# A change to a kernel

A Trainium2 kernel in raw Bass. Each change is traced through the code before it is run; then its result is given, and at the end why.

## The inputs

From the reference program:

~~~python
D_MODEL = 2048
BATCH = 1
SEQ = 512
DEPTH = 1
N_MEM = 256
N_MIXERS = 2
EXPAND = 2
INNER = EXPAND * D_MODEL
XA_HEADS = 4
XA_WIDTH = INNER // 4
XA_DIM = XA_WIDTH // XA_HEADS
MIX_WIDTH = INNER - XA_WIDTH
DN_HEAD_DIM = 128
DN_V_HEADS = MIX_WIDTH // DN_HEAD_DIM
DN_QK_HEADS = DN_V_HEADS // 2
DN_QK_WIDTH = DN_QK_HEADS * DN_HEAD_DIM
DN_CONV = 4
DN_CHUNK = 64
DN_MIX_COLS = 2 * DN_QK_WIDTH + MIX_WIDTH + 2 * DN_V_HEADS
DN_PROJ = DN_MIX_COLS + XA_WIDTH + INNER
SB_HEAD_DIM = 128
SB_HEADS = MIX_WIDTH // SB_HEAD_DIM
SB_BLOCK = 128
SB_MIX_COLS = 3 * MIX_WIDTH
SB_PROJ = SB_MIX_COLS + XA_WIDTH + INNER
EPS = 1e-6
PE_DIM = 256
MIX_WIDTH_2 = D_MODEL
ML_WIDTH = MIX_WIDTH_2 // 2
ML_HEADS = 4
ML_DV = ML_WIDTH // ML_HEADS
ML_DQK = ML_DV // 2
ML_QK = ML_HEADS * ML_DQK
ML_CONV = 4
ML_CHUNK = 64
HG_WIDTH = MIX_WIDTH_2 - ML_WIDTH
HG_EXPAND = 128
HG_HEADS = HG_WIDTH // HG_EXPAND
HG_DV = HG_WIDTH // HG_HEADS
HG_FDIM = HG_HEADS * HG_EXPAND
HG_CHUNK = 64
def setup_inputs(seed=0):
    out = dict(first_inputs(seed))
    for name, value in second_inputs(seed + 1).items():
        if name != "x":
            out[name + "_2"] = value
    return out
def setup_inputs(seed=0):
    import zlib
    import numpy as np
    out = dict(_drawn_inputs(seed))
    spreads = {}
    factors = {'norm_g': 3.185,
     'mem_norm_g': 8.0,
     'xa_q_norm_g': 8.0,
     'xa_k_norm_g': 8.0,
     'dn_out_norm_g': 20.991,
     'conv_b_2': 40.007,
     'ml_b_i_2': 64.0,
     'ml_norm_w_2': 49.296,
     'hg_norm_w_2': 28.896,
     'pe_norm_w_2': 200.0,
     'norm_w_2': 3.724,
     'hg_lb_2': 5.308,
     'p_2': 7.054,
     'w_pg_2': 8.0,
     'w_pe_2': 7.05}
    for name, (base, spread) in spreads.items():
        noise = np.random.default_rng([zlib.crc32(name.encode()), seed]).standard_normal(out[name].shape)
        drawn = base * np.exp(spread * noise) if base else spread * noise
        out[name] = __import__('jax').numpy.asarray(drawn.astype(out[name].dtype))
    for name, factor in factors.items():
        out[name] = (out[name] * factor).astype(out[name].dtype)
    return out
~~~

## The kernel

This version passes the check below. Parts that the changes do not touch are left out, as marked.

~~~python
from contextlib import ExitStack
import numpy as np
import concourse.bass as bass
from concourse import mybir
F32 = mybir.dt.float32
F32R = mybir.dt.float32r
U32 = mybir.dt.uint32
ALU = mybir.AluOpType
ACT = mybir.ActivationFunctionType
AX = mybir.AxisListType
P = 128
T = 512
D = 2048
KT = D // P
NB = T // P
M = 256
EPS = 1e-6
QKH = 12
VH = 2 * QKH
XH = 4
MLH = 4
HGH = 8
LEVELS = 7
W_MEM = 0
W_AB = 2 * (XH * 256) // P
W_XA = W_AB + 1
W_DN = W_XA + 4 * XH
W_OUT = W_DN + 6 * QKH
W_GATE = W_OUT + 2 * KT
W_ML = W_GATE + 1
W_HG = W_ML + 8 * MLH
W_OUT2 = W_HG + 4 * HGH
W_PE = W_OUT2 + KT
W_PG = W_PE + 2
W_END = W_PG + KT
_o = [0]
def _cols(n):
    _o[0] += n
    return _o[0] - n
C_NORM, C_MEMN = _cols(KT), _cols(KT)
C_XQ, C_XK = _cols(2), _cols(2)
C_DNOUT = _cols(1)
C_ALOG, C_DT = _cols(1), _cols(1)
C_DNCONV = _cols(QKH * 16)
C_NORM2 = _cols(KT)
C_IFB = _cols(1)
C_ML = _cols(MLH * 12)
C_HGL = _cols(2 * HGH)
C_HGN = _cols(HGH)
C_PEN, C_FIN = _cols(KT), _cols(KT)
NPAR = _o[0]
class Steps:
    def __init__(self, eng, sem, pad):
        self.eng, self.sem, self.pad = eng, sem, pad
        self.start, self.loop, self.k, self.last = 0, 0, 0, None
    def did(self, ins, sem=None, value=None):
        if sem is None:
            self.k += 1
            sem, value = self.sem, self.start + self.loop + self.k
        ins.then_inc(sem, 1)
        self.last = (sem, value)
    def wait(self):
        if self.last is not None:
            self.eng.wait_ge(*self.last)
    def settle(self):
        self.eng.sem_inc(self.pad, 1)
    def enter(self, i, per):
        self.start, self.k, self.per, self.last = self.start + self.k, 0, per, None
        self.loop = i * per
        if self.start > 0:
            self.last = (self.sem, self.start + self.loop)
    def leave(self, trips):
        assert self.k == self.per, ("steps in a trip", self.k)
        self.start, self.loop, self.k = self.start + trips * self.per, 0, 0
def tile_at(base, c, i=0, per=0):
    return (base + c) % 2, (base + c) // 2 + (per // 2) * i
def interleave(tiles, steps):
    parts = [("gemm", c, k) for c in range(tiles) for k in range(KT)]
    whole = sum(x[-1] for x in steps)
    order, done, due = [], 0, 0
    for n, part in enumerate(parts):
        while done < len(steps) and due * len(parts) <= n * whole:
            order.append(steps[done])
            due += steps[done][-1]
            done += 1
        order.append(part)
        if part[2] == KT - 1:
            order.append(("evict", part[1]))
    return order + steps[done:]
EARLY = 6
DN_STEPS = ([("qk_norm", 17), ("natural", 6), ("transposed", 5)]
            + [(s, l, g) for l in range(1, LEVELS) for s, g in (("half", 2.5), ("whole", 5))]
            + [(s, n, g) for n in range(NB) for s, g in (("rest", 2), ("update", 1.5), ("output", 2))]
            + [("head_out", 3)])
ML_STEPS = [("ml_scores", 30), ("ml_sums", 30), ("ml_out", 40)]
HG_STEPS = ([("hg_prep", 17), ("hg_diagonal", 3)] + [("hg_level", l, 4) for l in range(LEVELS)]
            + [("hg_state", 4), ("hg_mix", 3), ("hg_out", 4)])
ML_VECTOR_STEPS = 24
HG_VECTOR_STEPS = 26
def build(nc, weights, xT, memT, peT, params, consts, out):
    ctx = ExitStack()
    def sb(name, shape, dt=F32):
        return ctx.enter_context(nc.sbuf_tensor(name, shape, dt))
    def sem(name):
        return ctx.enter_context(nc.semaphore(name))
    with ctx:
# ... lines 107 to 116 left out
        eps = sb("eps", [P, 1])
        nul = sb("nul", [P, 1])
        arena = sb("arena", [P, 21504])
        def at(start, n=T):
            assert start + n <= 21504
            return arena[:, start:start + n]
        def halves(start, n=T):
            return at(start, 2 * n).rearrange("p (a t) -> p a t", a=2)
        stage = at(0, 4 * T).rearrange("p (s t) -> p s t", s=4)
        sqr = halves(2048)
        root, rstd = at(3072), at(3584)
        BASE = 4096
# ... lines 129 to 141 left out
        o_ = BASE
        cv = at(o_, 4 * T).rearrange("p (c t) -> p c t", c=4)
# ... lines 144 to 147 left out
        o_ += 520
        gcb = halves(o_)
        o_ += 1024
        qn, kn = at(o_), at(o_ + T)
        o_ += 1024
        def units(start):
            return at(start, 1024).rearrange("p (a n t) -> p a n t", a=2, n=NB)
        Nm, dT, NmT, X, XT, T1, kd, vn = (units(o_ + 1024 * k) for k in range(8))
        ort, yo = halves(o_), halves(o_ + 5 * 1024)
        o_ += 8 * 1024
        St, rr, uu = (at(o_ + 256 * k, 256).rearrange("p (a t) -> p a t", a=2) for k in range(3))
        o_ += 768
        cb = at(o_, 32).rearrange("p (b q a) -> p b q a", b=NB, q=4)
        cw = at(o_ + 32, 16)
        ke, qd = (at(o_ + 48), kn), (at(o_ + 48 + T), qn)
        assert o_ + 48 + 2 * T <= 20992
        xt = at(BASE, 8192).rearrange("p (k t) -> p k t", k=KT)
        ys = at(BASE + 8192, 8192).rearrange("p (k t) -> p k t", k=KT)
        o_ = BASE
# ... lines 167 to 178 left out
        o_ = BASE
# ... lines 180 to 186 left out
        gemm_ps = [ctx.enter_context(nc.psum_tensor(f"gemm_ps{i}", [P, T], F32)) for i in range(2)]
        bankA, bankB, bankC = (ctx.enter_context(nc.psum_tensor(f"bank{x}", [P, 2, T], F32)) for x in "ABC")
        def quad(bank):
            return bank[:, :, :].rearrange("p a (n t) -> p a n t", n=NB)
        y_dram = nc.dram_tensor("y_scratch", [2 * KT, P, T], F32)
        x2_dram = nc.dram_tensor("x2_scratch", [P, KT, T], F32)
        y2_dram = nc.dram_tensor("y2_scratch", [KT, P, T], F32)
        ml_dram = nc.dram_tensor("ml_scratch", [MLH, 2, T], F32)
        gc_dram = nc.dram_tensor("gc_scratch", [VH, T], F32)
# ... lines 196 to 217 left out
        def gains(c, n=1):
            return par[:, c:c + n]
        def used_before(tile, slot):
            return (tile + 1 - slot) // 2
        FILLS = [W_MEM, W_AB, W_OUT, W_OUT + KT, W_GATE, W_OUT2, W_PE, W_PG]
        CUT_AT = [0, KT, 2 * KT, 3 * KT, 4 * KT, 5 * KT, 6 * KT, 6 * KT + 2]
        GAINED = {0: 0, 1: 1, 4: 2, 7: 3}
        @block.sync
        def _(sp):
            for w in range(2):
                sp.dma_start(w_raw[:, w, :, :], weights[w]).then_inc(raw_loaded[w], 16)
            with sp.Fori(0, (W_END + 1) // 2 - 1) as i:
                for w in range(2):
                    sp.wait_ge(cut[w], i + 1)
                    sp.dma_start(w_raw[:, w, :, :], weights[bass.ds(2 * i + 2 + w, 1)].rearrange(
                        "a p k c -> p (a k) c")).then_inc(raw_loaded[w], 16)
            for w in range(2):
                sp.wait_ge(raw_loaded[w], 16 * ((W_END + 1) // 2))
        @block.gpsimd
        def _(pool):
            def low_tile(w, n):
                pool.wait_ge(s[f"mem_hi{w}"], n + 1)
                pool.tensor_tensor(w_lo[:, w, :, :], w_raw[:, w, :, :], w_hi[:, w, :, :].bitcast(F32),
                                   ALU.subtract).then_inc(cut[w], 1)
            def cut_tile(w, n, i):
                pool.wait_ge(raw_loaded[w], 16 * n + 16)
                if True:
                    pool.wait_ge(gemm_done[w], n)
                pool.tensor_tensor(w_hi[:, w, :, :].rearrange("p k c -> p (k c)"),
                                   w_raw[:, w, :, :].rearrange("p k c -> p (k c)"),
                                   nul[:, 0:1].to_broadcast([P, KT * P]), ALU.add).then_inc(pool_step, 1)
                pool.wait_ge(pool_step, 2 * i + w + 1)
                pool.tensor_tensor(w_lo[:, w, :, :], w_raw[:, w, :, :], w_hi[:, w, :, :].bitcast(F32),
                                   ALU.subtract).then_inc(cut[w], 1)
# ... lines 252 to 259 left out
        def _(pe):
# ... lines 261 to 275 left out
            def square_sums(q, width=T):
                for k in range(KT):
                    pe.wait_ge(s["squared"], KT * q + k + 1)
                    pe.matmul(bankA[:, 0, 0:width], ones, sqr[:, k % 2, 0:width], start=(k == 0),
                              stop=(k == KT - 1)).then_inc(s["sq_summed"], 1)
# ... lines 281 to 343 left out
            def dn_mix(step, j):
                if step[0] == "qk_norm":
                    for a in range(2):
                        pe.wait_ge(s["dq_sq"], 2 * j + a + 1)
                        pe.matmul(bankA[:, a, :], ones, sqr[:, a, :], start=True, stop=True).then_inc(s["dq_sum"], 1)
                elif step[0] == "natural":
                    pe.wait_ge(s["dq_norm"], 2 * j + 2)
                    for n in range(NB):
                        last = pe.transpose(bankB[:, 0, n * P:n * P + P], kn[:, n * P:n * P + P], ident)
                    last.then_inc(s["nat"], 1)
                    for a in range(2):
                        for n in range(NB):
                            last = pe.transpose(bankC[:, a, n * P:n * P + P], cv[:, 2 + a, n * P:n * P + P], ident)
                    last.then_inc(s["nat_v"], 1)
                    for n in range(NB):
                        b = slice(n * P, n * P + P)
                        pe.matmul(bankA[:, 0, b], kn[:, b], kn[:, b], start=True, stop=True)
                        last = pe.matmul(bankA[:, 1, b], kn[:, b], qn[:, b], start=True, stop=True)
                    last.then_inc(s["pair"], 1)
                elif step[0] == "transposed":
# ... lines 364 to 369 left out
                elif step[0] == "half":
                    pe.wait_ge(s["x_ready"], j + 1)
                    if step[1] > 1:
                        pe.wait_ge(s["lvl"], (LEVELS - 1) * j + step[1] - 1)
                    else:
                        pe.wait_ge(s["nT_sbuf"], j + 1)
# ... lines 376 to 380 left out
                elif step[0] == "whole":
                    pe.wait_ge(s["t1_sbuf"], (LEVELS - 1) * j + step[1])
                    if step[1] == 1:
                        pe.wait_ge(s["kd_ready"], j + 1)
# ... lines 385 to 392 left out
                elif step[0] == "rest":
                    if step[1] > 0:
                        pe.wait_ge(s["s_ready"], 3 * j + step[1])
                        for a in range(2):
                            last = pe.matmul(bankA[:, 0, a * P:a * P + P], ke[a][:, step[1] * P:step[1] * P + P],
# ... lines 398 to 418 left out
                elif step[0] == "head_out":
                    for a in range(2):
                        pe.wait_ge(s["o_sq"], 2 * j + a + 1)
                        pe.matmul(bankB[:, a, :], ones, sqr[:, a, :], start=True, stop=True).then_inc(s["o_sum"], 1)
            def dn_trip(g, j, tiles=True, mix=True):
                for step in interleave(6 if tiles else 0, DN_STEPS if mix else []):
                    if step[0] == "gemm":
                        gemm(W_DN, step[1], step[2], None, g, 6)
                    elif step[0] != "evict":
                        dn_mix(step, j)
# ... lines 429 to 448 left out
            def run_sum(q):
                pe.wait_ge(s["sq_acc"], KT * (q - 1))
                pe.matmul(bankA[:, 0, :], ones, root, start=True, stop=True).then_inc(s["run_summed"], 1)
            pe.wait_ge(s["o_root"], 2 * QKH)
            run_sum(2)
            for k in range(KT):
# ... lines 455 to 460 left out
            def ml_mix(step, j):
# ... lines 462 to 486 left out
                elif step[0] == "ml_out":
# ... lines 488 to 490 left out
                    last.then_inc(s["m_sum"], 1)
            def ml_trip(g, j, tiles=True, mix=True):
                for step in interleave(8 if tiles else 0, ML_STEPS if mix else []):
                    if step[0] == "gemm":
                        gemm(W_ML, step[1], step[2], None, g, 8)
                    elif step[0] != "evict":
                        ml_mix(step, j)
# ... lines 498 to 500 left out
            for step in interleave(4, ML_STEPS):
                if step[0] == "gemm":
                    gemm(W_HG, step[1], step[2])
                elif step[0] != "evict":
                    ml_mix(step, MLH - 1)
            def hg_mix(step, j):
                if step[0] == "hg_prep":
                    pe.wait_ge(s["h_cut"], j + 1)
# ... lines 509 to 514 left out
                elif step[0] == "hg_level":
                    l = step[1]
                    pe.wait_ge(s["h_wr"], LEVELS * j + l + 1)
                    w = (h_w0, h_w1)[l % 2]
                    for n in range(NB):
# ... lines 520 to 533 left out
                elif step[0] == "hg_out":
                    pe.wait_ge(s["h_sr"], j + 1)
                    pe.wait_ge(s["h_pred"], LEVELS * j + LEVELS)
                    for n in range(NB):
                        b = slice(n * P, n * P + P)
# ... lines 539 to 543 left out
                    pe.wait_ge(s["h_osq"], j + 1)
                    pe.matmul(bankC[:, 1, :], ones, sqr[:, 0, :], start=True, stop=True).then_inc(s["h_osum"], 1)
            def hg_trip(g, j, tiles=True, mix=True):
                for step in interleave(4 if tiles else 0, HG_STEPS if mix else []):
                    if step[0] == "gemm":
                        gemm(W_HG, step[1], step[2], None, g, 4)
                    elif step[0] != "evict":
                        hg_mix(step, j)
# ... lines 552 to 597 left out
        def _(v):
            d = Steps(v, dve_step, pad)
            def op(make, *args, sem=None, value=None):
                d.wait()
                d.did(make(*args), sem, value)
            def copy_after(make, *args, sem=None, value=None):
                d.wait()
                d.settle()
                d.did(make(*args), sem, value)
            def scaled(dst, base, c, i=0, per=0, width=T, rows=P):
                slot, n = tile_at(base, c, i, per)
                v.wait_ge(gemm_done[slot], n + 1)
                op(v.tensor_tensor, dst, gemm_ps[slot][0:rows, 0:width], rstd[0:rows, 0:width], ALU.mult,
                   sem=evicted[slot], value=n + 1)
            def reciprocal_root(q, width=T):
                v.wait_ge(s["root_ready"], q + 1)
                op(v.reciprocal, rstd[:, 0:width], root[:, 0:width], sem=s["rstd_ready"], value=q + 1)
# ... lines 615 to 618 left out
                def product(k):
                    op(v.tensor_scalar, stage[:, k % 4, 0:width], src[:, k, :], gains(gain + k), None, ALU.mult,
                       sem=s["staged"], value=KT * GAINED[f] + k + 1)
# ... lines 622 to 724 left out
            def dn_mix(step, j):
                if step[0] == "qk_norm":
                    d.wait()
                    d.settle()
                    d.did(v.tensor_copy(cb, cols[:, :, :, bass.ds(2 * j, 2)] if not isinstance(j, int)
                                        else cols[:, :, :, 2 * j:2 * j + 2]))
                    v.wait_ge(s["gc_loaded"], 16 * j + 16)
                    for a in range(2):
                        for n in range(NB):
                            g_row = gcb[:, a, n * P:n * P + P]
                            op(v.tensor_scalar, dT[:, a, n, :], g_row, cb[:, n, 0, a:a + 1], 0.0,
                               ALU.subtract, ALU.min)
                            op(v.tensor_scalar, Nm[:, a, n, :], g_row, cb[:, n, 0, a:a + 1], 0.0,
                               ALU.subtract, ALU.max,
                               sem=s["diff"] if (a, n) == (1, NB - 1) else None, value=j + 1)
                    for a, (dst, scale) in enumerate(((qn, P ** -0.5), (kn, 1.0))):
                        v.wait_ge(s["dq_root"], 2 * j + a + 1)
                        op(v.reciprocal, T1[:, a, 0:NB, :].rearrange("p n t -> p (n t)"),
                           T1[:, a, 0:NB, :].rearrange("p n t -> p (n t)"))
                        op(v.scalar_tensor_tensor, dst, cv[:, a, :], scale,
                           T1[:, a, 0:NB, :].rearrange("p n t -> p (n t)"), ALU.mult, ALU.mult,
                           sem=s["dq_norm"], value=2 * j + a + 1)
                elif step[0] == "natural":
                    v.wait_ge(s["pair"], j + 1)
                    v.wait_ge(s["expd"], 3 * j + 2)
                    for a in range(2):
                        for n in range(NB):
                            op(v.scalar_tensor_tensor, Nm[:, a, n, :], bankA[:, 0, n * P:n * P + P],
                               cb[:, n, 1, a:a + 1], Nm[:, a, n, :], ALU.mult, ALU.mult,
                               sem=s["n_ready"] if (a, n) == (1, NB - 1) else None, value=j + 1)
                    for a in range(2):
                        op(v.tensor_tensor, dT[:, a, :, :], dT[:, a, :, :], quad(bankA)[:, 1, :, :], ALU.mult)
                elif step[0] == "transposed":
# ... lines 758 to 762 left out
                    v.wait_ge(s["nT_sbuf"], j + 1)
                    copy_after(v.copy_predicated, XT[:, :, :, :].rearrange(flat),
                               lowT[:, 0:1, :].to_broadcast([P, 8, P]), quad(bankC).rearrange(flat),
                               sem=s["x_ready"], value=j + 1)
                    op(v.tensor_tensor, dT[:, :, :, :].rearrange(flat), dT[:, :, :, :].rearrange(flat),
                       incl[:, None, :].to_broadcast([P, 8, P]), ALU.mult)
                    for a in range(2):
                        for n in range(NB):
                            op(v.tensor_scalar, kd[:, a, n, :], bankB[:, 0, n * P:n * P + P],
                               cb[:, n, 2, a:a + 1], None, ALU.mult,
                               sem=s["kd_ready"] if (a, n) == (1, NB - 1) else None, value=j + 1)
                elif step[0] == "half" and step[1] == 2:
                    v.wait_ge(s["expd"], 3 * j + 3)
                    for a in range(2):
                        op(v.tensor_tensor, ke[a], kn, gcb[:, a, :], ALU.mult)
                        op(v.tensor_tensor, qd[a], qn, gcb[:, a, :], ALU.mult)
                elif step[0] == "whole":
                    flat = "p a n t -> p (a n) t"
                    v.wait_ge(s["dd"], (LEVELS - 1) * j + step[1])
                    if step[1] < LEVELS - 1:
                        copy_after(v.copy_predicated, X[:, :, :, :].rearrange(flat),
# ... lines 784 to 807 left out
                            mark = dict(sem=s["s_ready"] if a else None, value=3 * j + n + 1)
# ... lines 809 to 813 left out
                elif step[0] == "head_out":
                    v.wait_ge(s["gate"], 2 * j + 2)
                    for a in range(2):
# ... lines 817 to 820 left out
                        op(v.tensor_tensor, yo[:, a, :], yo[:, a, :], z_g[:, a, :], ALU.mult,
                           sem=s["dy_ready"], value=2 * j + a + 1)
            def dn_trip(g, j, tiles=True, mix=True):
                for step in interleave(6 if tiles else 0, DN_STEPS if mix else []):
                    if step[0] == "evict":
                        dn_evict(step[1], g)
                    elif step[0] != "gemm":
                        dn_mix(step, j)
            op(v.memset, raw[:, 0:3], 0.0)
            dn_trip(0, None, mix=False)
            with v.Fori(0, QKH - 1) as j:
                d.enter(j, DN_VECTOR_STEPS)
                dn_trip(j + 1, j)
            d.leave(QKH - 1)
            def add_tile(dst, base, c, i=0, per=0, q=None):
                slot, n = tile_at(base, c, i, per)
                v.wait_ge(gemm_done[slot], n + 1)
                op(v.tensor_tensor, dst, gemm_ps[slot][:, :], dst, ALU.add, sem=evicted[slot], value=n + 1)
                if q is not None:
                    add_squares(q, c if per == 0 else 2 * i + 2 + c, c)
            def add_squares(q, k, c):
                done = KT * (q - 2) + k + 1
                v.wait_ge(s["sq_run"], done)
                if isinstance(k, int) and k == 0:
                    op(v.tensor_copy, root, sqr[:, c, :], sem=s["sq_acc"], value=done)
                else:
                    op(v.tensor_tensor, root, root, sqr[:, c, :], ALU.add, sem=s["sq_acc"], value=done)
# ... lines 848 to 914 left out
            op(v.memset, m_raw[:, 0:3], 0.0)
            def head_copy(dst, src, at0, i, n):
                d.wait()
                d.settle()
                d.did(v.tensor_copy(dst, src[:, at0 + n * i:at0 + n * i + n] if isinstance(i, int)
                                    else src[:, bass.ds(at0 + n * i, n)]))
# ... lines 921 to 938 left out
            def ml_mix(step, j):
# ... lines 940 to 969 left out
                elif step[0] == "ml_out":
# ... lines 971 to 973 left out
                    for a in range(2):
                        op(v.scalar_tensor_tensor, m_h[:, a, :], m_h[:, a, :], m_gain[:, a:a + 1], m_den,
                           ALU.mult, ALU.mult)
                        op(v.tensor_tensor, m_y[:, a, :], m_h[:, a, :], m_g[:, a, :], ALU.mult,
                           sem=s["m_yr"] if a else None, value=j + 1)
            def ml_trip(g, j, tiles=True, mix=True):
                for step in interleave(8 if tiles else 0, ML_STEPS if mix else []):
                    if step[0] == "evict":
                        ml_evict(step[1], g)
                    elif step[0] != "gemm":
                        ml_mix(step, j)
                if tiles:
                    v.wait_ge(s["m_gate"], g + 1)
                    op(v.tensor_tensor, m_g[:, :, :], m_o[:, :, :], m_z[:, :, :], ALU.mult,
                       sem=s["m_gated"], value=g + 1)
                d.wait()
# ... lines 990 to 994 left out
            def hg_evict(c, g):
                first = isinstance(g, int) and g == 0
                if c == 0 and not first:
                    v.wait_ge(s["h_gs"], g)
                if c == 3 and not first:
                    v.wait_ge(s["h_vT"], g)
                scaled((hg_in, hq_in, hf_in, hi_in)[c], W_HG, c, g, 4)
# ... lines 1002 to 1008 left out
            def by_pair(x, l):
                return x.rearrange("p (b t) -> p b t", t=2 << l)
            blocks = "p (n t) -> p n t"
            def exponents(l, j):
                h = 1 << l
                bv, dv = by_pair(h_b, l), by_pair((h_d, h_d1)[l % 2], l)
                ref = bv[:, :, h - 1:h].to_broadcast([P, T // (2 * h), h])
                op(v.tensor_tensor, dv[:, :, h:2 * h], bv[:, :, h:2 * h], ref, ALU.subtract)
                op(v.tensor_tensor, dv[:, :, 0:h], ref, bv[:, :, 0:h], ALU.subtract,
                   sem=s["h_dr"], value=LEVELS * j + l + 1)
            def merge(l, j):
                v.wait_ge(s["h_pr"], LEVELS * j + l + 1)
                d.wait()
                d.settle()
                d.did(v.copy_predicated(h_a.rearrange(blocks, n=NB), lowT[:, l:l + 1, :].to_broadcast([P, NB, P]),
                                        bankA[:, l % 2, :].rearrange(blocks, n=NB)),
                      s["h_pred"], LEVELS * j + l + 1)
            def hg_mix(step, j):
                if step[0] == "hg_prep":
                    d.wait()
# ... lines 1029 to 1045 left out
                elif step[0] == "hg_level":
# ... lines 1047 to 1052 left out
                    if l + 1 < LEVELS:
                        exponents(l + 1, j)
                    v.wait_ge(s["h_ex"], LEVELS * j + l + 1)
                    op(v.tensor_tensor, by_pair(w, l)[:, :, h:2 * h], by_pair(h_q, l)[:, :, h:2 * h],
                       dv[:, :, h:2 * h], ALU.mult)
# ... lines 1058 to 1078 left out
                elif step[0] == "hg_out":
# ... lines 1080 to 1083 left out
                    op(v.tensor_tensor, h_y, h_rt, h_gate, ALU.mult, sem=s["h_yr"], value=j + 1)
            def hg_trip(g, j, tiles=True, mix=True):
                for step in interleave(4 if tiles else 0, HG_STEPS if mix else []):
                    if step[0] == "evict":
                        hg_evict(step[1], g)
                    elif step[0] != "gemm":
                        hg_mix(step, j)
# ... lines 1091 to 1094 left out
            def low_part(f, k, src):
                v.wait_ge(act_hi, CUT_AT[f] + k + 1)
                op(v.tensor_tensor, a_lo[:, k, :], src, a_hi[:, k, :].bitcast(F32), ALU.subtract,
                   sem=act_lo, value=CUT_AT[f] + k + 1)
# ... lines 1099 to 1130 left out
            def gated(c, base, i=0, per=0):
                slot, n = tile_at(base, c, i, per)
                k = c if per == 0 else 2 * i + 2 + c
                x_, e_ = ((xt[:, k, :], ets[:, k, :]) if isinstance(k, int) else
                          (a[:, bass.ds(k, 1), :].rearrange("p k t -> p (k t)") for a in (xt, ets)))
                v.wait_ge(gemm_done[slot], n + 1)
                op(v.tensor_tensor, stage[:, c, :], gemm_ps[slot][:, :], rstd, ALU.mult, sem=evicted[slot],
                   value=n + 1)
                v.wait_ge(s["sg_out"], k + 1)
                op(v.tensor_tensor, stage[:, c, :], stage[:, c, :], e_, ALU.mult)
                op(v.tensor_tensor, x_, x_, stage[:, c, :], ALU.add, sem=s["x_new"], value=k + 1)
                add_squares(4, k, c)
# ... lines 1143 to 1154 left out
        def _(act):
            d = Steps(act, act_step, pad)
            def op(dst, src, func, sem=None, value=None, **kw):
                d.wait()
                d.did(act.activation(dst, src, func, **kw), sem, value)
# ... lines 1160 to 1180 left out
            act.dma_start(con[:, 0:4, :], consts[:, 0:4, :]).then_inc(const_loaded, 16)
            act.dma_start(con[:, 4:4 + 2 * LEVELS, :], consts[:, 4:4 + 2 * LEVELS, :]).then_inc(const_loaded, 16)
            def high_tile(t):
                w, n = tile_at(W_MEM, t)
                act.wait_ge(raw_loaded[w], 16 * n + 16)
                if n > 0:
                    act.wait_ge(gemm_done[w], n)
                op(w_hi[:, w, :, :], w_raw[:, w, :, :], ACT.Copy, s[f"mem_hi{w}"], n + 1)
# ... lines 1189 to 1225 left out
            for h in range(XH):
                for step in XA_ORDER:
# ... lines 1228 to 1248 left out
                    elif step[0] == "values":
                        act.wait_ge(s["y_ready"], 2 * h + 2)
                        act.dma_start(y_dram[VH + 2 * h:VH + 2 * h + 2].rearrange("a p t -> p a t"),
                                      xy[:, :, :]).then_inc(s["y_stored"], 16)
            def load_decay(j):
                rows = gc_dram[bass.ds(2 * j, 2), :] if not isinstance(j, int) else gc_dram[2 * j:2 * j + 2, :]
                act.dma_start(gcb[:, :, :], rows[None, :, :].to_broadcast([P, 2, T])).then_inc(s["gc_loaded"], 16)
            def gates(g):
                for c in range(2):
                    slot, n = tile_at(W_DN, c, g, 6)
                    act.wait_ge(evicted[slot], n + 1)
                    op(z_g[:, c, :], z_in[:, c, :], ACT.Silu, s["gate"], 2 * g + c + 1)
            def dn_mix(step, j):
                if step[0] == "qk_norm":
                    for a in range(2):
                        op(sqr[:, a, :], cv[:, a, :], ACT.Square, s["dq_sq"], 2 * j + a + 1)
                    for a in range(2):
                        act.wait_ge(s["dq_sum"], 2 * j + a + 1)
                        op(T1[:, a, :, :].rearrange("p n t -> p (n t)"), bankA[:, a, :], ACT.Sqrt, s["dq_root"],
                           2 * j + a + 1, bias=eps[:, :])
                    act.wait_ge(s["diff"], j + 1)
                    op(dT[:, :, :, :], dT[:, :, :, :], ACT.Exp, s["expd"], 3 * j + 1)
                    op(Nm[:, :, :, :], Nm[:, :, :, :], ACT.Exp, s["expd"], 3 * j + 2, scale=-1.0)
                    op(gcb[:, :, :], gcb[:, :, :], ACT.Exp, s["expd"], 3 * j + 3)
                elif step[0] == "natural":
                    act.wait_ge(s["nat_v"], j + 1)
                    for a in range(2):
                        op(vn[:, a, :, :].rearrange("p n t -> p (n t)"), bankC[:, a, :], ACT.Copy, s["vn_sbuf"],
                           2 * j + a + 1)
                elif step[0] == "transposed":
                    act.wait_ge(s["nT"], j + 1)
                    op(NmT[:, :, :, :], quad(bankC), ACT.Copy, s["nT_sbuf"], j + 1)
                elif step[0] == "half":
                    act.wait_ge(s["t1"], (LEVELS - 1) * j + step[1])
                    op(T1[:, :, :, :], quad(bankA), ACT.Copy, s["t1_sbuf"], (LEVELS - 1) * j + step[1])
                elif step[0] == "update":
                    act.wait_ge(s["u"], NB * j + step[1] + 1)
                    op(uu[:, :, :], bankB[:, 0, 0:2 * P].rearrange("p (a t) -> p a t", a=2), ACT.Copy, s["u_sbuf"],
                       NB * j + step[1] + 1)
                elif step[0] == "head_out":
                    act.wait_ge(s["o"], NB * j + NB)
                    for a in range(2):
                        op(sqr[:, a, :], bankC[:, a, :], ACT.Square, s["o_sq"], 2 * j + a + 1)
                    for a in range(2):
                        act.wait_ge(s["o_sum"], 2 * j + a + 1)
                        op(ort[:, a, :], bankB[:, a, :], ACT.Sqrt, s["o_root"], 2 * j + a + 1, bias=eps[:, :],
                           scale=1.0 / P)
                    act.wait_ge(s["dy_ready"], 2 * j + 2)
                    y_rows = y_dram[bass.ds(2 * j, 2)] if not isinstance(j, int) else y_dram[2 * j:2 * j + 2]
                    act.dma_start(y_rows.rearrange("a p t -> p a t"), yo[:, :, :]).then_inc(s["dy_stored"], 16)
            def dn_trip(g, j, tiles=True, mix=True):
                for step in interleave(6 if tiles else 0, DN_STEPS if mix else []):
                    if step[0] == "evict" and step[1] >= 2:
                        act.wait_ge(s["conv"], 4 * g + step[1] - 1)
                        op(cv[:, step[1] - 2, :], cv[:, step[1] - 2, :], ACT.Silu, s["silu"], 4 * g + step[1] - 1)
                    elif step[0] not in ("gemm", "evict"):
                        dn_mix(step, j)
                if tiles:
                    gates(g)
                    load_decay(g)
                if mix:
                    act.wait_ge(s["dy_stored"], 16 * j + 16)
            dn_trip(0, None, mix=False)
            with act.Fori(0, QKH - 1) as j:
                d.enter(j, 0)
                dn_trip(j + 1, j)
            d.leave(QKH - 1)
            def load_early(k):
                act.dma_start(stage[:, k % 4:k % 4 + 2, :], y_dram[k:k + 2].rearrange("a p t -> p a t")).then_inc(
                    s[f"early_y{k // 2 % 2}"], 16)
            for k in range(0, 4, 2):
                load_early(k)
            for w in range(2):
                act.wait_ge(gemm_done[w], used_before(W_OUT, w))
            for step in interleave(EARLY, DN_STEPS):
                if step[0] == "gemm":
                    if step[1] == 0:
# ... lines 1326 to 1332 left out
                elif step[0] != "evict":
                    dn_mix(step, QKH - 1)
                    if step[0] == "natural":
                        act.wait_ge(s["dq_norm"], 2 * QKH)
                        act.wait_ge(s["gate"], 2 * QKH)
                        act.dma_start(xt[:, 0:EARLY, :], xT[:, 0:EARLY, :]).then_inc(s["early_x"], 16)
            act.wait_ge(s["dy_stored"], 16 * QKH)
            act.dma_start(xt[:, EARLY:KT, :], xT[:, EARLY:KT, :]).then_inc(s["src_loaded"], 16)
            act.wait_ge(s["y_stored"], 16 * XH)
            act.dma_start(ys, y_dram[KT:2 * KT].rearrange("a p t -> p a t")).then_inc(s["ys_loaded"], 16)
            act.wait_ge(s["ys_loaded"], 16)
            squares_and_high(None, 3, ys, gain=False)
            def run_square(q, k, c):
                if not isinstance(k, int) or KT * (q - 2) + k >= 2:
                    act.wait_ge(s["sq_acc"], KT * (q - 2) + k - 1)
                src = xt[:, k, :] if isinstance(k, int) else xt[:, bass.ds(k, 1), :].rearrange("p k t -> p (k t)")
                d.wait()
                d.settle()
                d.did(act.activation(sqr[:, c, :], src, ACT.Square), s["sq_run"], KT * (q - 2) + k + 1)
            def run_squares(q, base):
                def one(k, c, slot, n):
                    act.wait_ge(evicted[slot], n + 1)
                    run_square(q, k, c)
                for c in range(2):
                    one(c, c, *tile_at(base, c))
                with act.Fori(0, KT // 2 - 1) as i:
                    d.enter(i, 0)
                    for c in range(2):
                        one(2 * i + 2 + c, c, *tile_at(base + 2, c, i, 2))
                d.leave(KT // 2 - 1)
            def run_root(q):
                act.wait_ge(s["run_summed"], q - 1)
                op(root, bankA[:, 0, :], ACT.Sqrt, s["root_ready"], q + 1, bias=eps[:, :], scale=1.0 / D)
# ... lines 1366 to 1385 left out
            def ml_mix(step, j):
# ... lines 1387 to 1395 left out
                elif step[0] == "ml_out":
# ... lines 1397 to 1402 left out
                    act.dma_start(y_rows.rearrange("a p t -> p a t"), m_y[:, :, :]).then_inc(s["m_yst"], 16)
            def ml_trip(g, j, tiles=True, mix=True):
                for step in interleave(8 if tiles else 0, ML_STEPS if mix else []):
                    if step[0] == "evict" and step[1] in (4, 5):
# ... lines 1407 to 1428 left out
            act.wait_ge(s["m_yst"], 16 * MLH)
            def hg_mix(step, j):
                if step[0] == "hg_prep":
                    slot, n = tile_at(W_HG, 2, j, 4)
# ... lines 1433 to 1439 left out
                elif step[0] == "hg_level":
                    act.wait_ge(s["h_dr"], LEVELS * j + step[1] + 1)
                    x = (h_d, h_d1)[step[1] % 2]
                    op(x, x, ACT.Exp, s["h_ex"], LEVELS * j + step[1] + 1)
# ... lines 1444 to 1450 left out
                elif step[0] == "hg_out":
# ... lines 1452 to 1457 left out
                    act.dma_start(y_row.rearrange("a p t -> p (a t)"), h_y).then_inc(s["h_yst"], 16)
            def hg_trip(g, j, tiles=True, mix=True):
                for step in interleave(4 if tiles else 0, HG_STEPS if mix else []):
                    if step[0] not in ("gemm", "evict"):
                        hg_mix(step, j)
                if tiles:
                    slot, n = tile_at(W_HG, 0, g, 4)
                    act.wait_ge(evicted[slot], n + 1)
                    op(h_gate, hg_in, ACT.Silu, s["h_gs"], g + 1)
                if mix:
                    act.wait_ge(s["h_yst"], 16 * j + 16)
# ... lines 1469 to 1473 left out
            def load_y2(k):
                n = min(2, KT - 1 - k)
                act.dma_start(stage[:, k % 4:k % 4 + n, :], y2_dram[k:k + n].rearrange("a p t -> p a t")).then_inc(
                    s[f"early_y{k // 2 % 2}"], 16)
# ... lines 1478 to 1507 left out
            def gate(c, base, i=0, per=0):
                slot, n = tile_at(base, c, i, per)
                k = c if per == 0 else 2 * i + 2 + c
                act.wait_ge(evicted[slot], n + 1)
                op(stage[:, c, :], stage[:, c, :], ACT.Sigmoid, s["sg_out"], k + 1)
                act.wait_ge(s["x_new"], k + 1)
                run_square(4, k, c)
# ... lines 1515 to 1526 left out
XA_ORDER = ([("gemm", c, k) if k < KT else ("evict", c) for c in range(2) for k in range(KT + 1)]
# ... lines 1528 to 1530 left out
DN_VECTOR_STEPS = 74
def kernel(**inputs):
# ... lines 1533 to 1535 left out
    def tiles(w):
        k, c = w.shape
        return w.reshape(k // D, KT, P, c // P, P).transpose(0, 3, 2, 1, 4).reshape(-1, P, KT, P)
    def padded(w, at, columns):
        r = np.zeros((D, P), np.float32)
        for start, c in zip(at, columns):
            r[:, start:start + c.shape[1]] = c
        return tiles(r)
    w = f["dn_w_in"][0]
    qk, mix = QKH * P, VH * P
# ... lines 1546 to 1571 left out
    def by_row_block(a, width):
        return np.ascontiguousarray(a.T.reshape(-1, P, width).transpose(1, 0, 2))
# ... lines 1574 to 1609 left out
    handles = [nc.dram_tensor(n, a.shape, F32, kind="ExternalInput").ap() for n, a in arrays.items()]
    out = nc.dram_tensor("y_out", (P, KT, T), F32, kind="ExternalOutput").ap()
# ... lines 1612 to 1615 left out
~~~

## The check

Each version is built for the chip and then run in the instruction-level simulator with its race detector on. The run must end, and the outputs must be finite and agree with the reference within bounds. A version can fail by a data race, a semaphore race, a deadlock, NaN or inf, wrong values, a read of memory that it has not written, or a refusal by the build. The simulator fills memory that was never written with NaN and refuses most reads of bytes that still belong to an earlier tile.

## Change 1, to the kernel above

~~~diff
--- before.py
+++ after.py
@@ -88,13 +88,14 @@
             order.append(("evict", part[1]))
     return order + steps[done:]
 EARLY = 6
-DN_STEPS = ([("qk_norm", 17), ("natural", 6), ("transposed", 5)]
-            + [(s, l, g) for l in range(1, LEVELS) for s, g in (("half", 2.5), ("whole", 5))]
+DN_STEPS = ([("qk_norm", 36), ("natural", 6), ("transposed", 5)]
+            + [(s, l, g) for l in range(1, LEVELS) for s, g in (("half", 2), ("whole", 4))]
             + [(s, n, g) for n in range(NB) for s, g in (("rest", 2), ("update", 1.5), ("output", 2))]
-            + [("head_out", 3)])
+            + [("head_out", 5)])
 ML_STEPS = [("ml_scores", 30), ("ml_sums", 30), ("ml_out", 40)]
-HG_STEPS = ([("hg_prep", 17), ("hg_diagonal", 3)] + [("hg_level", l, 4) for l in range(LEVELS)]
-            + [("hg_state", 4), ("hg_mix", 3), ("hg_out", 4)])
+HG_STEPS = ([("hg_start", 9), ("hg_prep", 12), ("hg_diagonal", 2)]
+            + [("hg_level", l, 3.5) for l in range(LEVELS)]
+            + [("hg_state", 4), ("hg_mix", 3), ("hg_out", 5)])
 ML_VECTOR_STEPS = 24
 HG_VECTOR_STEPS = 26
 def build(nc, weights, xT, memT, peT, params, consts, out):
@@ -153,7 +154,7 @@
         def units(start):
             return at(start, 1024).rearrange("p (a n t) -> p a n t", a=2, n=NB)
         Nm, dT, NmT, X, XT, T1, kd, vn = (units(o_ + 1024 * k) for k in range(8))
-        ort, yo = halves(o_), halves(o_ + 5 * 1024)
+        ort, yo = halves(o_), halves(o_ + 6 * 1024)
         o_ += 8 * 1024
         St, rr, uu = (at(o_ + 256 * k, 256).rearrange("p (a t) -> p a t", a=2) for k in range(3))
         o_ += 768
@@ -351,6 +352,7 @@
                     for n in range(NB):
                         last = pe.transpose(bankB[:, 0, n * P:n * P + P], kn[:, n * P:n * P + P], ident)
                     last.then_inc(s["nat"], 1)
+                    pe.wait_ge(s["silu"], 4 * j + 4)
                     for a in range(2):
                         for n in range(NB):
                             last = pe.transpose(bankC[:, a, n * P:n * P + P], cv[:, 2 + a, n * P:n * P + P], ident)
@@ -728,6 +730,13 @@
                     d.settle()
                     d.did(v.tensor_copy(cb, cols[:, :, :, bass.ds(2 * j, 2)] if not isinstance(j, int)
                                         else cols[:, :, :, 2 * j:2 * j + 2]))
+                    for a, (dst, scale) in enumerate(((qn, P ** -0.5), (kn, 1.0))):
+                        v.wait_ge(s["dq_root"], 2 * j + a + 1)
+                        op(v.reciprocal, T1[:, a, 0:NB, :].rearrange("p n t -> p (n t)"),
+                           T1[:, a, 0:NB, :].rearrange("p n t -> p (n t)"))
+                        op(v.scalar_tensor_tensor, dst, cv[:, a, :], scale,
+                           T1[:, a, 0:NB, :].rearrange("p n t -> p (n t)"), ALU.mult, ALU.mult,
+                           sem=s["dq_norm"], value=2 * j + a + 1)
                     v.wait_ge(s["gc_loaded"], 16 * j + 16)
                     for a in range(2):
                         for n in range(NB):
@@ -737,13 +746,6 @@
                             op(v.tensor_scalar, Nm[:, a, n, :], g_row, cb[:, n, 0, a:a + 1], 0.0,
                                ALU.subtract, ALU.max,
                                sem=s["diff"] if (a, n) == (1, NB - 1) else None, value=j + 1)
-                    for a, (dst, scale) in enumerate(((qn, P ** -0.5), (kn, 1.0))):
-                        v.wait_ge(s["dq_root"], 2 * j + a + 1)
-                        op(v.reciprocal, T1[:, a, 0:NB, :].rearrange("p n t -> p (n t)"),
-                           T1[:, a, 0:NB, :].rearrange("p n t -> p (n t)"))
-                        op(v.scalar_tensor_tensor, dst, cv[:, a, :], scale,
-                           T1[:, a, 0:NB, :].rearrange("p n t -> p (n t)"), ALU.mult, ALU.mult,
-                           sem=s["dq_norm"], value=2 * j + a + 1)
                 elif step[0] == "natural":
                     v.wait_ge(s["pair"], j + 1)
                     v.wait_ge(s["expd"], 3 * j + 2)
@@ -766,6 +768,7 @@
                                sem=s["x_ready"], value=j + 1)
                     op(v.tensor_tensor, dT[:, :, :, :].rearrange(flat), dT[:, :, :, :].rearrange(flat),
                        incl[:, None, :].to_broadcast([P, 8, P]), ALU.mult)
+                    v.wait_ge(s["dy_stored"], 16 * j + 16)
                     for a in range(2):
                         for n in range(NB):
                             op(v.tensor_scalar, kd[:, a, n, :], bankB[:, 0, n * P:n * P + P],
@@ -827,6 +830,7 @@
                     elif step[0] != "gemm":
                         dn_mix(step, j)
             op(v.memset, raw[:, 0:3], 0.0)
+            v.sem_inc(s["dy_stored"], 16)
             dn_trip(0, None, mix=False)
             with v.Fori(0, QKH - 1) as j:
                 d.enter(j, DN_VECTOR_STEPS)
@@ -1258,14 +1262,15 @@
                     slot, n = tile_at(W_DN, c, g, 6)
                     act.wait_ge(evicted[slot], n + 1)
                     op(z_g[:, c, :], z_in[:, c, :], ACT.Silu, s["gate"], 2 * g + c + 1)
-            def dn_mix(step, j):
+            def qk_roots(g):
+                for a in range(2):
+                    op(sqr[:, a, :], cv[:, a, :], ACT.Square, s["dq_sq"], 2 * g + a + 1)
+                for a in range(2):
+                    act.wait_ge(s["dq_sum"], 2 * g + a + 1)
+                    op(T1[:, a, :, :].rearrange("p n t -> p (n t)"), bankA[:, a, :], ACT.Sqrt, s["dq_root"],
+                       2 * g + a + 1, bias=eps[:, :])
+            def dn_mix(step, j, g=None):
                 if step[0] == "qk_norm":
-                    for a in range(2):
-                        op(sqr[:, a, :], cv[:, a, :], ACT.Square, s["dq_sq"], 2 * j + a + 1)
-                    for a in range(2):
-                        act.wait_ge(s["dq_sum"], 2 * j + a + 1)
-                        op(T1[:, a, :, :].rearrange("p n t -> p (n t)"), bankA[:, a, :], ACT.Sqrt, s["dq_root"],
-                           2 * j + a + 1, bias=eps[:, :])
                     act.wait_ge(s["diff"], j + 1)
                     op(dT[:, :, :, :], dT[:, :, :, :], ACT.Exp, s["expd"], 3 * j + 1)
                     op(Nm[:, :, :, :], Nm[:, :, :, :], ACT.Exp, s["expd"], 3 * j + 2, scale=-1.0)
@@ -1285,6 +1290,9 @@
                     act.wait_ge(s["u"], NB * j + step[1] + 1)
                     op(uu[:, :, :], bankB[:, 0, 0:2 * P].rearrange("p (a t) -> p a t", a=2), ACT.Copy, s["u_sbuf"],
                        NB * j + step[1] + 1)
+                    if step[1] == NB - 1 and g is not None:
+                        act.wait_ge(s["s_ready"], 3 * j + 3)
+                        load_decay(g)
                 elif step[0] == "head_out":
                     act.wait_ge(s["o"], NB * j + NB)
                     for a in range(2):
@@ -1293,21 +1301,22 @@
                         act.wait_ge(s["o_sum"], 2 * j + a + 1)
                         op(ort[:, a, :], bankB[:, a, :], ACT.Sqrt, s["o_root"], 2 * j + a + 1, bias=eps[:, :],
                            scale=1.0 / P)
+                    if g is not None:
+                        qk_roots(g)
                     act.wait_ge(s["dy_ready"], 2 * j + 2)
                     y_rows = y_dram[bass.ds(2 * j, 2)] if not isinstance(j, int) else y_dram[2 * j:2 * j + 2]
                     act.dma_start(y_rows.rearrange("a p t -> p a t"), yo[:, :, :]).then_inc(s["dy_stored"], 16)
-            def dn_trip(g, j, tiles=True, mix=True):
-                for step in interleave(6 if tiles else 0, DN_STEPS if mix else []):
+            def dn_trip(g, j, mix=True):
+                for step in interleave(6, DN_STEPS if mix else []):
                     if step[0] == "evict" and step[1] >= 2:
                         act.wait_ge(s["conv"], 4 * g + step[1] - 1)
                         op(cv[:, step[1] - 2, :], cv[:, step[1] - 2, :], ACT.Silu, s["silu"], 4 * g + step[1] - 1)
                     elif step[0] not in ("gemm", "evict"):
-                        dn_mix(step, j)
-                if tiles:
-                    gates(g)
+                        dn_mix(step, j, g)
+                if not mix:
+                    qk_roots(g)
                     load_decay(g)
-                if mix:
-                    act.wait_ge(s["dy_stored"], 16 * j + 16)
+                gates(g)
             dn_trip(0, None, mix=False)
             with act.Fori(0, QKH - 1) as j:
                 d.enter(j, 0)
@@ -1316,6 +1325,7 @@
             def load_early(k):
                 act.dma_start(stage[:, k % 4:k % 4 + 2, :], y_dram[k:k + 2].rearrange("a p t -> p a t")).then_inc(
                     s[f"early_y{k // 2 % 2}"], 16)
+            act.wait_ge(s["dy_stored"], 16 * QKH)
             for k in range(0, 4, 2):
                 load_early(k)
             for w in range(2):
@@ -1336,7 +1346,7 @@
                         act.wait_ge(s["dq_norm"], 2 * QKH)
                         act.wait_ge(s["gate"], 2 * QKH)
                         act.dma_start(xt[:, 0:EARLY, :], xT[:, 0:EARLY, :]).then_inc(s["early_x"], 16)
-            act.wait_ge(s["dy_stored"], 16 * QKH)
+            act.wait_ge(s["dy_stored"], 16 * QKH + 16)
             act.dma_start(xt[:, EARLY:KT, :], xT[:, EARLY:KT, :]).then_inc(s["src_loaded"], 16)
             act.wait_ge(s["y_stored"], 16 * XH)
             act.dma_start(ys, y_dram[KT:2 * KT].rearrange("a p t -> p a t")).then_inc(s["ys_loaded"], 16)
~~~

### Trace

1. Hunks, in order.
- `DN_STEPS`: weights of qk_norm, half, whole and head_out. `HG_STEPS`: a new entry `hg_start` and new weights.
- `yo` moves from `o_ + 5*1024` (T1) to `o_ + 6*1024` (kd).
- PE natural: a new wait on `silu`.
- Vector qk_norm: the reciprocal and scale block moves ahead of the `gc_loaded` wait.
- Vector transposed: a new wait on `dy_stored` before kd. Vector start: `v.sem_inc(s["dy_stored"], 16)`.
- ACT: `qk_roots` is split out and called in head_out for the next head. `load_decay` moves to update n=3. The per-trip `dy_stored` wait goes. `gates` goes last.
- ACT tail: a wait `16 * QKH` before `load_early`, and a later wait raised by 16.

2. DN interleave. The new sum is 36+6+5+36+22+5 = 110 over 96 parts. The start positions are: qk_norm n=0; natural 36·96 = 3456 ≤ n·110, so n=32; transposed n=37; half 1 n=42; head_out 105·96 = 10080, so n=92. Evicts follow n=15, 31, 47, 63, 79, 95. Natural used to sit at n=17, before evict 1, and now follows it. In the loop, tiles 0 and 1 are z tiles (`gates` reads `z_in[:, c, :]`), whose previous reader ran at the end of ACT's last trip, so no cycle arises from that. `dn_evict` itself is left out.

3. Can the tail lock up? ACT issues the `early_x` load into `xt[:, 0:EARLY]` only in natural, and W_OUT evict 0 on Vector may need it (left out). If so, Vector stands at evict 0 while PE must reach natural. Natural is appended at n=32 ahead of `("gemm", 2, 0)`, since the while loop runs before `order.append(part)`. PE therefore needs only tiles 0 and 1, one per slot, whose earlier occupants are DN tiles that Vector has evicted. `dq_norm` comes from qk_norm at n=0, before evict 0. No cycle here; with the sum held at 110, 36 fits below the 36.67 at which natural would fall behind tile 2.

4. ACT now asks for `dq_sum` of head g=j+1 inside trip j's head_out. PE issues those matmuls in trip j+1's qk_norm, its first step. Does PE reach it with ACT blocked? PE has tile 5, k=12..15 left. Its slot was last used by tile 3, evicted by Vector after n=63, before head_out. PE then waits `dq_sq` 2g+1 and 2g+2, which the two Squares deliver before ACT's `dq_sum` wait. Vector in head_out needs `o_root`, issued before `qk_roots`, and `gate` 2j+2 from the preceding trip. After the loop, head 11's sums come from the tail's qk_norm at n=0. Nothing printed makes PE wait on ACT first, though lines 429 to 448 are left out.

5. Are the inputs of `qk_roots(g)` ready? It reads cv[0] and cv[1]. ACT does their Silu at evicts 2 and 3 (n=47, 63), before n=92, chained by `d.wait()`. In trip 0 the call follows all evicts. cv[3] gets its Silu after n=95, so `dq_norm` no longer implies it. The added `pe.wait_ge(s["silu"], 4 * j + 4)` supplies that: the value for c=5 is 4g+4, exact for g=j.

6. Buffers of `qk_roots`.
- sqr: the o squares are read by PE into `o_sum`, and ACT waits both before the new Squares.
- bankA: PE overwrites it once `dq_sq` arrives, which follows `o` ≥ NB·j+NB. The rest readers lie upstream of u, uu and o. Vector's head_out is then on bankC and ort.
- T1: its last PE readers are the whole steps, earlier in PE order than o. The Trainium skill's TensorE page says matmuls complete in program order. The old `yo` in T1 would have collided, and it has moved.

7. `yo` in kd. PE's printed kd wait is in whole, and its kd reads would be in the output steps, all before the last o increment. Vector writes `yo` after `o_root`, hence after o. The store reads `yo` until done, and the next kd write waits `dy_stored` ≥ 16j+16. With the seed of 16: j=0 sees 16 at once; j=1 needs 32, store 0 done; j=11 needs 192, eleven stores done. At most one store is in flight, because store j follows `dy_ready`, which follows that wait. So partial increments of two DMAs cannot blend.

8. Is the seed a semaphore race? The sequencer increment precedes everything Vector does for the heads, and the first store needs `dy_ready` from Vector, so the two sources are ordered. The skill's DMA page advises a semaphore at 0 at first DMA use. Here the base is a full 16, and every wait is a multiple of 16 that includes it, so each threshold still means whole transfers. The printed code already uses `sem_inc` on an engine. The tail waits agree: 192 for stores 0 to 10, enough for `load_early` rows; 16·12+16 = 208 for all twelve before `xt[:, EARLY:KT]`.

9. gcb. Load j+1 goes out in trip j after `s_ready` ≥ 3j+3. Readers before it: Vector's diffs, ACT's Exp, and the ke/qd products in half 2, all earlier in Vector order than the n=2 mark. Whether a later step reads gcb lies in left-out lines; the state decay, marked at n ≤ 2, is covered. Counts: load 0 in the prologue, loads 1 to 11 in trips 0 to 10, and Vector waits 16j+16 before using each. Load j+1 cannot start before that wait of trip j, so only one is in flight. In the tail g is None, so no thirteenth load occurs.

10. Vector's moved block. The number of ops without a named semaphore is the same, so 74 holds. It overwrites kn and qn, aliases of ke[1] and qd[1]; the `dq_root` wait follows o of the previous head, so PE is done. Nm overlays ort, which Vector itself read earlier. Vector waits `dq_root` before giving `diff`, and ACT gives `dq_root` before waiting `diff`. ACT reaches evict 5 and `gates` using conv from Vector's evict 5, which precedes the next qk_norm.

11. ACT's chain. All `qk_roots` ops carry named semaphores, so `enter(j, 0)` still holds. The last op of a trip remains the gates Silu; the next trip's first op touches dT after `diff`. z_g is overwritten after `dy_ready` 2j+2, so Vector has read it.

12. HG. The printed branches have none for `hg_start`, so as printed it is a spacer; `hg_mix` is partly left out. The sum is 59.5 over 64 parts: prep n=10, diagonal 23, levels 25, 29, 33, 37, 40, 44, 48, then 52, 56, 59. Prep still precedes evict 0. Level 2 moves from n=31 to 33, past evict 1; levels 3 to 6 already followed it, so the same buffers are already overwritten there. HG_VECTOR_STEPS is unaffected by an empty step.

13. Weighing: no printed fault. The riskiest new access is the `yo` store out of the kd slot across the trip edge, closed by `v.wait_ge(s["dy_stored"], 16 * j + 16)`. What remains is unseen gcb readers, unseen tail waits and the seeded DMA semaphore. The forecast is a pass.

Verdict before the run: it passes the check (chance of passing: 82 in 100).

### Result

The version passed the check.

## Why change 1 passed

A near version failed with a data race:

~~~text
RaceCondition: Single-core race (core 0)
READ(arena) without proper synchronization with prior op WRITE(arena) which is Activation instruction #185, but this READ is only synchronized with Activation instructions through #183.
Prior Instruction I-9244 : ACT Activation wait:S[dq_root]>=R[Activation_tmp_9227] out=[dt.float32@arena_set+5632:[[21504, 128], [1, 512]]] in=[dt.float32@arena_set+5632:[[21504, 128], [1, 512]], 0, 1, 0] func=ActivationFunctionType.Silu  update:S[silu]++1
[cut]
~~~

From that version to this one (the hunks that bear on the fault; 3 others are left out):

~~~diff
--- before.py
+++ after.py
@@ -352,4 +353,5 @@
                         last = pe.transpose(bankB[:, 0, n * P:n * P + P], kn[:, n * P:n * P + P], ident)
                     last.then_inc(s["nat"], 1)
+                    pe.wait_ge(s["silu"], 4 * j + 4)
                     for a in range(2):
                         for n in range(NB):
~~~

The change starts the q/k norm of the next head inside ACT's head_out: `qk_roots(g)` runs at n=92, while the Silu of `cv[:, 3, :]` follows evict 5, after n=95. In the kernel before the change, the Squares came in the next trip's qk_norm, after all four Silus on ACT, so `dq_sq`, `dq_sum`, `dq_root` and then PE's `dq_norm` wait in natural also covered cv[3]. After the move that chain ends before the last Silu.

The near version shows the gap. Its prior instruction is a Silu that waits on `dq_root` and writes arena offset 5632, which is 4096 + 3·512, so cv[3]. That wait is the `d.wait()` of `op` on the ACT step before it, a Sqrt that raises `dq_root`, so there too `qk_roots` ran ahead of this Silu. The part of the message printed here does not name the reader; it is likely PE's transpose of `cv[:, 2 + a, ...]` at a=1. This version adds `pe.wait_ge(s["silu"], 4 * j + 4)` just before those transposes, and evict 5 raises `silu` to 4g+4. The rule comes from the message: a read must be synchronized with the prior write, and a semaphore given by an earlier ACT instruction does not cover a later one.

On a chip. No chip run of this version is shown, and a pass in the simulator leaves that open.

The trace in hindsight. The forecast was right. Step 5 decided it: it saw that cv[3] gets its Silu after n=95, that `dq_norm` "no longer implies it", and that the added wait supplies 4g+4. The pass settles for the simulator the open doubts of step 8 (the seed of 16 on `dy_stored`) and step 7 (`yo` in the kd slot). Steps 2, 3, 4, 7, 9 and 12 leaned in part on left-out lines: `dn_evict`, W_OUT evict 0 on Vector, the PE tail, the state reads, later readers of `gcb`, and the full `hg_mix`, where `hg_start` was taken as a spacer.

To carry over. When a producer chain is moved earlier on one engine, list every buffer that its semaphore also covered by program order, and check that each write now issued after it has its own wait at the reader.
